# A change to a kernel

A Trainium2 kernel in raw Bass. Each change is traced through the code before it is run; then its result is given, and at the end why.

## The inputs

From the reference program:

~~~python
D_MODEL = 1024
BATCH = 1
SEQ = 1024
DEPTH = 1
ML_WIDTH = D_MODEL // 2
ML_HEADS = 4
ML_HEAD_DIM = ML_WIDTH // ML_HEADS
ML_CHUNK = 128
G_WIDTH = D_MODEL // 4
G_HEADS = 4
G_HEAD_DIM = G_WIDTH // G_HEADS
G_CHUNK = 128
C_WIDTH = D_MODEL // 4
C_GROUPS = 4
CONV_WIDTH = 31
MIX_WIDTH = ML_WIDTH + G_WIDTH + C_WIDTH
P_IN = 4 * ML_WIDTH + 2 * ML_HEADS + 2 * G_WIDTH + 2 * C_WIDTH
N_EXPERTS = 16
N_GROUPS = 4
EXPERTS_PER_GROUP = N_EXPERTS // N_GROUPS
TOP_K = 2
D_EXPERT = D_MODEL // 2
DEEPNORM_ALPHA = (2.0 * DEPTH) ** 0.25
DEEPNORM_BETA = (8.0 * DEPTH) ** -0.25
LN_EPS = 1e-5
kernel_name = "hybrid_mlstm_gmlp_conv_groupmoe_deepnorm"
~~~

The reference program's inputs, by name, type and shape:

~~~text
x: float32 [1, 1024, 1024]
w_in: float32 [1, 1024, 3080]
b_in: float32 [1, 3080]
mlstm_norm_w: float32 [1, 512]
gmlp_norm_w: float32 [1, 256]
gmlp_norm_b: float32 [1, 256]
gmlp_ws: float32 [1, 4, 128, 128]
gmlp_bs: float32 [1, 4, 128]
conv_w: float32 [1, 31, 256]
conv_b: float32 [1, 256]
conv_norm_w: float32 [1, 256]
conv_norm_b: float32 [1, 256]
w_out: float32 [1, 1024, 1024]
ln1_w: float32 [1, 1024]
ln1_b: float32 [1, 1024]
router_w: float32 [1024, 16]
router_b: float32 [16]
w_gate: float32 [1, 16, 1024, 512]
w_up: float32 [1, 16, 1024, 512]
w_down: float32 [1, 16, 512, 1024]
ln2_w: float32 [1, 1024]
ln2_b: float32 [1, 1024]
~~~

## The kernel

This version passes the check below. Parts that the changes do not touch are left out, as marked.

~~~python
from contextlib import ExitStack
import concourse.bass as bass
import numpy as np
from concourse import mybir
F32 = mybir.dt.float32
F32R = mybir.dt.float32r
I32 = mybir.dt.int32
BF16 = mybir.dt.bfloat16
ALU = mybir.AluOpType
AF = mybir.ActivationFunctionType
AX = mybir.AxisListType
P = 128
D = 1024
SEQ = 1024
KC = D // P
T = SEQ // P
# ... lines 17 to 23 left out
NE = 16
NG = 4
EG = NE // NG
DE = 512
FC = DE // P
ALPHA = 2.0 ** 0.25
LN_EPS = 1e-5
ML_EPS = 1e-6
# ... lines 32 to 38 stand in the diff
C_GV = C_GU + GW
C_CA = C_GV + GW
GROUPS = [(C_GATE, 2 * HEADS + GW), (C_GV, GW), (C_CA, 2 * CW), (C_Q, MLW), (C_K, MLW), (C_V, MLW), (C_O, MLW)]
JOBS = 8
# ... lines 43 to 48 stand in the diff
        self.c, self.n, self.r, self.b = c, n, r, n % 2
    def plus(self, d):
        n = self.n + d
        return Chunk(self.c + d, n, self.r + (n // 2 - self.n // 2))
def chunk_steps(eng, step, own=None):
# ... lines 54 to 78 left out
    def link(self, ins):
        self.eng.wait_ge(self.sem, self.done(ins))
# ... lines 81 to 85 left out
def hybrid_kernel(nc, x, w_in, b_in, mlstm_norm_w, gmlp_norm_w, gmlp_norm_b, gmlp_ws, gmlp_bs,
# ... lines 87 to 89 left out
    with ctx:
        def sb(name, shape, dt=F32):
            return ctx.enter_context(nc.sbuf_tensor(name, shape, dt))
        def sem(name):
            return ctx.enter_context(nc.semaphore(name))
# ... lines 95 to 97 left out
        out_tiles = out[0].rearrange("(t p) n -> t p n", p=P)
# ... lines 99 to 103 left out
        k_dram = dram("k_scratch", (SEQ, MLW))
        v_dram = dram("v_scratch", (SEQ, MLW))
        og_dram = dram("og_scratch", (SEQ, MLW))
        hb_dram = dram("hb_scratch", (SEQ, GW))
        q_dram = dram("q_scratch", (P, HEADS, SEQ))
        nm_dram = dram("nm_scratch", (T * HEADS, P))
        x1_dram = dram("x1_scratch", (P + SEQ, D))
        acc_dram = dram("sum_scratch", (P + SEQ, D))
        gate_dram = dram("gate_scratch", (P + SEQ, NE))
# ... lines 113 to 121 left out
        arena = sb("arena", [P, 12352 + 2048])
        stage = arena[:, 0:12288].rearrange("p (s n) -> p s n", s=UNITS)
# ... lines 124 to 130 left out
        def at(phase, *shape):
            n = int(np.prod(shape))
            o = used[phase]
            used[phase] = o + n
            assert used[phase] <= NF, (phase, used[phase])
            v = work[:, o:o + n]
            if len(shape) == 2:
                v = v.rearrange("p (a b) -> p a b", a=shape[0])
            elif len(shape) == 3:
                v = v.rearrange("p (a b c) -> p a b c", a=shape[0], b=shape[1])
            return v
        ident = sb("ident", [P, P])
        tri = sb("tri", [P, P])
        ones = sb("ones", [P, P])
        small = sb("small", [P, SMALL])
        small_used = [0]
        def sm(*shape):
            n = int(np.prod(shape))
            o = small_used[0]
            small_used[0] = o + n
            assert o + n <= SMALL, o + n
            v = small[:, o:o + n]
            if len(shape) == 2:
                v = v.rearrange("p (a b) -> p a b", a=shape[0])
            elif len(shape) == 3:
                v = v.rearrange("p (a b c) -> p a b c", a=shape[0], b=shape[1])
            return v
        NC_ = T * HEADS
        uS = sm(NC_)
        w4 = sm(4, NC_)
        logits = sm(T, NE)
        cols = sm(80)
# ... lines 163 to 166 left out
        slot = sm(2, T)
        st_a = sm(T, 6)
        mv_a = sm(T, 2)
        rs_a = sm(T)
        st_b = sm(HEADS, 6)
        mv_b = sm(HEADS, 2)
        rs_b = sm(HEADS)
        den = sm(HEADS)
# ... lines 175 to 182 stand in the diff
        i_desc = sm(NE)
        i_thr = sm(T - 1)
        i_tok = sm(1)
        tok1 = sb("tile_tokens", [P, 1], I32)[:, :]
        tok_gate = sb("tile_gates", [P, 1], I32)[:, :]
        tok_out = sb("tile_sums", [P, 1], I32)[:, :]
        parts = sb("slot_parts", [P, 2, 2, T], I32)
# ... lines 190 to 195 stand in the diff
        mlw = at("a", MLW)
        gnw = at("a", 2, GW)
        wsT = at("a", HEADS, P)
        ev = at("a", 4, 512)
# ... lines 200 to 239 left out
        ones_bf = whole[:, 2 * T * (P + 64) + T * NE:2 * T * (P + 64) + T * NE + P]
# ... lines 241 to 245 left out
        more_than = at("c", NE, T - 1)
        partf = at("c", 2, 2, T)
        hot_tile = at("c", 2 * T, 32)
        tok_sum = at("c", 64)
# ... lines 250 to 255 stand in the diff
        first_sum = at("c", 2)
        hot_first = hot_hi.rearrange("p i n -> p (i n)").rearrange("p (t n) -> p t n", n=P)
        used["d"] = 3072
        sil = at("d", DE)
        hid = at("d", DE)
        xe = at("d", D)
        ys = at("d", D)
        ln2 = at("d", 2, D)
        psum = ctx.enter_context(nc.psum_tensor("banks", [P, 8, 512], F32))
        def bank(i):
            return psum[:, i, :]
# ... lines 267 to 280 left out
        st_full = [sem(f"stage{i}_loaded") for i in range(UNITS)]
# ... lines 282 to 289 left out
        dve_own, act_own = sem("dve_own"), sem("act_own")
# ... lines 291 to 303 left out
        fin_std = sem("ln2_deviation")
# ... lines 305 to 319 left out
        xw_hi, xw_lo, xw_used = sem("expert_hi"), sem("expert_lo"), sem("expert_units_used")
        idx_ready, xe_in, xeT_ps, xe_hi, xe_lo = (
            sem(n) for n in ("tile_tokens_ready", "rows_gathered", "rows_transposed", "rows_hi", "rows_lo"))
# ... lines 323 to 326 left out
        gates_ready, gates_out, gate_idx_ready, gate_in, sum_index_ready, out_idx_ready, acc_done = (
            sem(n) for n in ("gates_ready", "gates_stored", "gate_tokens_ready", "gates_gathered", "sum_index_ready",
                             "tile_sums_ready", "sums_complete"))
        gate_ps, up_ps, sil_sb, hid_sb, hidT_ps, hr_hi, hr_lo, y_ps, y_sb, y_out = (
            sem(n) for n in ("gate_ready", "up_ready", "silu_ready", "hidden_ready", "hidden_transposed", "hidden_hi",
                             "hidden_lo", "down_ready", "down_copied", "down_stored"))
        fin_stats, bias_ready, fin_diag, fin_ps, out_ready, stored = (
            sem(n) for n in ("ln2_stats", "bias_parts_ready", "ln2_scales_ready", "result_summed", "result_ready", "stored"))
        block = ctx.enter_context(nc.Block())
        waits_passed = sem("waits_passed")
        def wait_apart(eng, signal, count):
            eng.wait_ge(signal, count)
            eng.sem_inc(waits_passed, 1)
# ... lines 340 to 348 left out
        BEFORE = [staged_count(n) // 16 for n in (32, 33, 34, 35, 20, 21, 22, 23)] + [2] * 4
        O_BANK = (2, 3, 4, 2, 3, 4, 6, 7)
        def unit_source(e, u):
            if u < 8:
                return (gate_v, up_v)[u // 4][bass.ds(e, 1), :, 2 * (u % 4):2 * (u % 4) + 2, :].rearrange("e p k n -> p (e k) n")
            a, f = divmod(u - 8, 2)
            return down_v[bass.ds(e, 1), :, a, f, :].rearrange("e p n -> p (e n)")
# ... lines 356 to 361 left out
        def wait_unit_used(eng, u, e, g):
            if u % 4 == 3:
                eng.wait_ge((gate_ps, up_ps, y_ps)[u // 4], (2 * g + 2) if u // 4 == 1 else (g + 1))
            else:
                eng.wait_ge(xw_used, e * 9 + (u // 4) * 3 + u % 4 + 1)
        def each_tile(eng, regs, body, own=None):
            g_reg, low, high = (eng.alloc_register(f"{regs}_{n}") for n in ("tile", "counts", "later_counts"))
            eng.reg_mov(g_reg, 0)
            for i, reg in enumerate((low, high)):
                eng.reg_mov(reg, eng.value_load(ntiles[0:1, i:i + 1], min_val=0, max_val=WORD))
            if own:
                own.settle()
            def one(e, last, more):
                if own:
                    own.settle()
                body(e, eng.snap(g_reg, min_val=0, max_val=TILES_MAX - 1), last, more)
                if own:
                    own.settle()
                eng.reg_add(g_reg, g_reg, 1)
            def expert(e, more):
                extra = eng.snap(eng.snap(low) & (T - 1), min_val=0, max_val=T - 1)
                eng.reg_mov(low, (eng.snap(low) >> 3) + ((eng.snap(high) & (T - 1)) << 21))
                eng.reg_mov(high, eng.snap(high) >> 3)
                with eng.If(extra > 0):
                    with eng.Fori(0, extra):
                        one(e, False, more)
                one(e, True, more)
            with eng.Fori(0, NE - 1) as i:
                expert(eng.snap(i, min_val=0, max_val=NE - 2), True)
            expert(NE - 1, False)
            if own:
                own.settle()
            return eng.snap(g_reg, min_val=NE, max_val=TILES_MAX)
        def load_unit(sp, e, u):
            sp.dma_start(unit_slot(u), unit_source(e, u)).then_inc(st_full[u], 16)
        def sp_experts(sp):
            sp.wait_ge(lg_ps, PRIMED + T)
            sp.wait_ge(x1_out, PRIMED + 32 * T)
            for u in range(8, UNITS):
                load_unit(sp, 0, u)
            sp.wait_ge(gates_ready, 1)
            sp.dma_start(gate_dram[P:P + SEQ, :].rearrange("(t p) e -> p t e", p=P), rt[:, 2]).then_inc(gates_out, 16)
            with sp.Fori(1, NE) as i:
                e = sp.snap(i, min_val=1, max_val=NE - 1)
                for u in range(UNITS):
                    sp.wait_ge(xw_lo, UNITS * (e - 1) + u + 1)
                    load_unit(sp, e, u)
            sp.wait_ge(xw_lo, UNITS * NE)
# ... lines 410 to 421 stand in the diff
        bias_sum = arena[0:3, 9728 + D:9728 + 2 * D]
        scales = [sil[:, i * P:(i + 1) * P] for i in range(2)]
        def pool_experts(pool, own):
            def gather(j):
                pool.wait_ge(xe_in, 16 * j)
                pool.tensor_copy(tok1, tok[:, bass.ds(j, 1)]).then_inc(idx_ready, 1)
                pool.wait_ge(xeT_ps, j)
                wait_apart(pool, idx_ready, j)
                pool.indirect_dma_start(out=xe, out_offset=None, in_=x1_dram,
                                        in_offset=bass.IndirectOffsetOnAxis(ap=tok1, axis=0)).then_inc(xe_in, 16)
            def gather_gates(j, first=False):
                if not first:
                    pool.wait_ge(gate_in, 16 * j)
                pool.tensor_copy(tok_gate, tok[:, bass.ds(j, 1)]).then_inc(gate_idx_ready, 1)
                wait_apart(pool, gate_idx_ready, j + 1)
                pool.indirect_dma_start(out=gate_rows, out_offset=None, in_=gate_dram,
                                        in_offset=bass.IndirectOffsetOnAxis(ap=tok_gate, axis=0)).then_inc(gate_in, 16)
            def add_rows(g):
                pool.wait_ge(y_out, ADDED + 16 * g)
                pool.tensor_copy(tok_out, tok_sums[:, bass.ds(g, 1)]).then_inc(out_idx_ready, 1)
                pool.wait_ge(y_sb, PRIMED + g + 1)
# ... lines 443 to 454 stand in the diff
            pool.indirect_dma_start(out=xe, out_offset=None, in_=x1_dram,
                                    in_offset=bass.IndirectOffsetOnAxis(ap=tok1, axis=0)).then_inc(xe_in, 16)
            pool.wait_ge(tok_ready, 1)
            gather(1)
            pool.wait_ge(gates_out, 16)
            gather_gates(0, True)
            for i, src in enumerate((ln2_w[0], ln2_b[0])):
                pool.dma_start(ln2[:, i, :], src.partition_broadcast(P)).then_inc(y_out, 16)
# ... lines 463 to 472 stand in the diff
            flat = disp.rearrange("p t e -> p (t e)")
            pe.matmul(bank(0)[:, 0:n], stri, flat, start=True, stop=False)
            for j in range(1, T):
                pe.matmul(bank(0)[:, j * NE:n], ones_bf, flat[:, 0:n - j * NE], start=False, stop=(j == T - 1))
            for t in range(T):
                last = pe.matmul(bank(1)[:, 0:NE], ones_bf, disp[:, t, :], start=(t == 0), stop=(t == T - 1))
# ... lines 479 to 483 left out
            def transpose_rows(j):
                pe.wait_ge(xe_in, j * 16 + 16)
                for k in range(KC):
                    last = pe.transpose(psum[:, 4 + k // 4, (k % 4) * P:(k % 4 + 1) * P], xe[:, k:D:KC], ident[:, :])
                last.then_inc(xeT_ps, 1)
            def transpose_hidden(g, a):
                pe.wait_ge(hid_sb, 2 * g + a + 1)
                for f in range(2):
                    last = pe.transpose(bank(hidT_bank[a])[:, f * P:(f + 1) * P], hid[:, a * DH2 + f:(a + 1) * DH2:2], ident[:, :])
                last.then_inc(hidT_ps, 1)
            def body(e, g, last_tile, more):
                pe.wait_ge(xe_lo, g + 1)
                for k in range(KC):
                    if k % 2 == 0:
                        pe.wait_ge(xw_lo, e * UNITS + k // 2 + 1)
                    for i, (hx, hw) in enumerate(PASSES):
                        last = pe.matmul(bank(0), XR[:, hx, k, :], wg[:, hw, k, :], start=(k == 0 and i == 0), stop=(k == KC - 1 and i == 2))
                    if last_tile and k % 2 == 1 and k < KC - 1:
                        last.then_inc(xw_used, 1)
                last.then_inc(gate_ps, 1)
                for a in range(2):
                    for k in range(KC):
                        if a == 0 and k % 2 == 0:
                            pe.wait_ge(xw_lo, e * UNITS + 4 + k // 2 + 1)
                        if a == 1 and k == KC // 2:
                            transpose_hidden(g, 0)
                        for i, (hx, hw) in enumerate(PASSES):
                            last = pe.matmul(bank(up_bank[a])[:, 0:DH2], XR[:, hx, k, :], wu[:, hw, k, a * DH2:(a + 1) * DH2],
                                             start=(k == 0 and i == 0), stop=(k == KC - 1 and i == 2))
# ... lines 513 to 519 stand in the diff
                    if f % 2 == 0:
                        pe.wait_ge(hr_lo, 2 * g + f // 2 + 1)
                    pe.wait_ge(xw_lo, e * UNITS + 8 + f + 1)
                    for i, (hx, hw) in enumerate(PASSES):
                        for half in range(2):
                            last = pe.matmul(bank(2 + half), HR[:, hx, f, :], wd[:, hw, f, half * 512:half * 512 + 512],
                                             start=(f == 0 and i == 0), stop=(f == FC - 1 and i == 2))
                    if last_tile and f < FC - 1:
                        last.then_inc(xw_used, 1)
                last.then_inc(y_ps, 1)
            pe.wait_ge(xe_in, 16)
            for k in range(KC):
                last = pe.transpose(psum[:, 4 + k // 4, (k % 4) * P:(k % 4 + 1) * P], xe[:, k:D:KC], ident[:, :])
                if k == KC // 2 - 1:
                    last.then_inc(first_T, 1)
            last.then_inc(xeT_ps, 1)
            pe.wait_ge(hot_ready, 1)
            for i in range(2 * T):
                last = pe.matmul(bank(2)[:, 0:64], hot_lo[:, i, :], hot_hi[:, i, :], start=(i == 0), stop=(i == 2 * T - 1))
            last.then_inc(tok_ps, 1)
            pe.wait_ge(ntiles_ready, 1)
# ... lines 541 to 554 stand in the diff
            if before:
                wait_unit_used(act, u, *before)
            act.activation(unit_split(u, 0), unit_slot(u), AF.Copy).then_inc(xw_hi, 1)
        def expert_lo(dve, e, u, count):
            dve.wait_ge(xw_hi, count)
            dve.tensor_tensor(unit_split(u, 1), unit_slot(u), unit_split(u, 0).bitcast(F32), ALU.subtract).then_inc(xw_lo, 1)
        def act_experts(act, own):
# ... lines 562 to 565 left out
            for u in range(4, UNITS):
                split_hi(0, u, None)
            def rows_hi(j):
                act.wait_ge(xeT_ps, j + 1)
                act.activation(XR[:, 0], psum[:, 4:6, :].rearrange("p a (k n) -> p (a k) n", n=P), AF.Copy).then_inc(xe_hi, 1)
            for half, transposed, signal in ((0, first_T, first_hi), (1, xeT_ps, xe_hi)):
                act.wait_ge(transposed, 1)
                act.activation(XR[:, 0, half * 4:half * 4 + 4, :], bank(4 + half).rearrange("p (k n) -> p k n", n=P), AF.Copy).then_inc(signal, 1)
            def hidden_hi(g, a):
                act.wait_ge(hidT_ps, 2 * g + a + 1)
                act.activation(HR[:, 0, 2 * a:2 * a + 2], bank(hidT_bank[a])[:, 0:DH2].rearrange("p (f n) -> p f n", f=2), AF.Copy).then_inc(hr_hi, 1)
            def body(e, g, last_tile, more):
                def split(*units):
                    if last_tile and more:
                        for u in units:
                            split_hi(e + 1, u, (e, g))
                act.wait_ge(gate_ps, g + 1)
                act.activation(sil, bank(0), AF.Silu).then_inc(sil_sb, 1)
                split(0, 1)
                hidden_hi(g, 0)
# ... lines 586 to 591 stand in the diff
                act.wait_ge(y_ps, g + 1)
                act.wait_ge(y_out, ADDED + g * 16)
                act.wait_ge(gate_in, g * 16 + 16)
                act.activation(ys, psum[:, 2:4, :].rearrange("p a n -> p (a n)"), AF.Copy,
                               scale=gate_rows[:, bass.ds(e, 1)]).then_inc(y_sb, 1)
# ... lines 597 to 611 stand in the diff
            def grp(v):
                return v.rearrange("p t (g e) -> p (t g) e", g=NG)
            def over(v, n):
                return v.unsqueeze(2).to_broadcast([P, T, n])
            dve.wait_ge(rt_exp, 1)
# ... lines 617 to 625 left out
            def first_max(dst, src, desc, n):
                own.link(dve.tensor_reduce(mx, src, AX.X, ALU.max))
                own.link(dve.tensor_tensor(dst, src, over(mx, n), ALU.is_equal))
                own.link(dve.tensor_tensor(dst, dst, desc.unsqueeze(1).to_broadcast([P, T, n]), ALU.mult))
                own.link(dve.tensor_reduce(mx, dst, AX.X, ALU.max))
                own.link(dve.tensor_tensor(dst, dst, over(mx, n), ALU.is_equal))
# ... lines 632 to 638 left out
            own.link(dve.tensor_scalar(gsel, gsel, 1.0, -NEG, ALU.subtract, ALU.mult))
# ... lines 640 to 650 left out
            dve.tensor_tensor(hot_first, i_lo.unsqueeze(1).to_broadcast([P, T, P]), over(first_key, P), ALU.is_equal).then_inc(first_hot_ready, 1)
# ... lines 652 to 654 left out
            dve.scalar_tensor_tensor(tok1, first_sum[:, 1:2], float(P), first_sum[:, 0:1], ALU.mult, ALU.add).then_inc(first_tok_ready, 1)
# ... lines 656 to 658 left out
            dve.scalar_tensor_tensor(rtv(2), rtv(2), 1.0 / ALPHA, over(mx, NE), ALU.mult, ALU.mult).then_inc(gates_ready, 1)
# ... lines 660 to 662 left out
            own.link(dve.tensor_scalar(cnt[:, 2, :], cnt[:, 1, :], 1.0, float(P), ALU.add, ALU.mult))
            own.link(dve.memset(cnt[:, 4, :], 0.0))
            own.link(dve.tensor_tensor_scan(cnt[:, 3, :], cnt[:, 2, :], cnt[:, 4, :], 0.0, ALU.add, ALU.add))
            own.link(dve.tensor_tensor(cnt[:, 4, :], cnt[:, 3, :], cnt[:, 2, :], ALU.subtract))
# ... lines 667 to 670 left out
            own.link(dve.tensor_scalar(parts[:, 0], sloti[:, :, :], P - 1, None, ALU.bitwise_and))
            own.link(dve.tensor_scalar(parts[:, 1], sloti[:, :, :], 7, None, ALU.logical_shift_right))
            own.link(dve.tensor_copy(partf, parts[:, :, :, :]))
            dve.tensor_tensor(hot_lo, i_lo.unsqueeze(1).to_broadcast([P, 2 * T, P]),
                              partf[:, 0].rearrange("p a t -> p (a t)").unsqueeze(2).to_broadcast([P, 2 * T, P]), ALU.is_equal)
            own.link(dve.tensor_tensor(hot_tile, i_lo[:, 0:32].unsqueeze(1).to_broadcast([P, 2 * T, 32]),
                                       partf[:, 1].rearrange("p a t -> p (a t)").unsqueeze(2).to_broadcast([P, 2 * T, 32]), ALU.is_equal))
# ... lines 678 to 685 left out
            for half, copied, signal in ((0, first_hi, first_lo), (1, xe_hi, xe_lo)):
                dve.wait_ge(copied, 1)
                dve.tensor_tensor(XR[:, 1, half * 4:half * 4 + 4, :], bank(4 + half).rearrange("p (k n) -> p k n", n=P),
                                  XR[:, 0, half * 4:half * 4 + 4, :].bitcast(F32), ALU.subtract).then_inc(signal, 1)
            dve.wait_ge(tok_ps, 1)
            own.link(dve.tensor_copy(tok_sum, bank(2)[:, 0:64]))
# ... lines 692 to 698 stand in the diff
                dve.wait_ge(xe_hi, j + 1)
                dve.tensor_tensor(XR[:, 1], psum[:, 4:6, :].rearrange("p a (k n) -> p (a k) n", n=P), XR[:, 0].bitcast(F32),
                                  ALU.subtract).then_inc(xe_lo, 1)
            for u in range(4, UNITS):
                split_lo(0, u)
            dve.wait_ge(ntiles_ready, 1)
            def hidden(g, a):
                half = slice(a * DH2, (a + 1) * DH2)
                dve.wait_ge(up_ps, 2 * g + a + 1)
                dve.wait_ge(sil_sb, g + 1)
                dve.tensor_tensor(hid[:, half], sil[:, half], bank(up_bank[a])[:, 0:DH2], ALU.mult).then_inc(hid_sb, 1)
            def hidden_lo(g, a):
# ... lines 711 to 721 stand in the diff
                hidden(g, 1)
# ... lines 723 to 755 stand in the diff
                sp.dma_start(stage[:, t, :], x_tiles[t]).then_inc(st_full[t], 16)
            load_x_tile(0)
            n = 0
            for c0, width in GROUPS:
                for u in range(4):
# ... lines 761 to 764 left out
                    sp.dma_start(staged_unit(n)[:, 0:2 * width].rearrange("p (k n) -> p k n", k=2),
                                 win_v[:, 2 * u:2 * u + 2, c0:c0 + width]).then_inc(st_full[staged_slot(n)], 16)
# ... lines 767 to 770 left out
            def load_wout(ks):
                for k in ks:
                    sp.dma_start(stage[:, WOUT_SLOT[k], :], wout_v[k]).then_inc(st_full[WOUT_SLOT[k]], 16)
# ... lines 774 to 776 left out
            for rows_out in (x1_dram, acc_dram):
# ... lines 778 to 780 left out
            def load_kqv(ch):
                c, b = ch.c, ch.b
                rng = bass.ds(c * P, P)
# ... lines 784 to 786 left out
            def load_nm(ch):
                sp.dma_start(nm[ch.b], nm_dram[bass.ds(ch.c * HEADS, HEADS), :].partition_broadcast(P)).then_inc(nm_in[ch.b], 16)
            def load_og_hb(ch):
                b, rng = ch.b, bass.ds(ch.c * P, P)
                sp.dma_start(hbin[b], hb_dram[rng, :]).then_inc(og_hb_in[b], 16)
                sp.dma_start(og[b], og_dram[rng, :].rearrange("p (h n) -> p h n", h=HEADS)).then_inc(og_hb_in[b], 16)
            def load_x(ch):
                sp.dma_start(xin[ch.b], x[0][bass.ds(ch.c * P, P), :]).then_inc(x_in[ch.b], 16)
            def store_x1(ch):
                sp.wait_ge(x1_ready, ch.c + 1)
                for rows_out in (x1_dram, acc_dram):
                    sp.dma_start(rows_out[bass.ds(P + ch.c * P, P), :], x1s).then_inc(x1_out, 16)
# ... lines 799 to 847 left out
        def _(pool):
            own = Links(pool, sem("pool_own"), "pool_links")
            for s in (lg_read, x1_out, x1T_ps, lg_ps, y_sb):
                pool.sem_inc(s, PRIMED)
            pool.memset(ones[:, :], 1.0)
            own.link(pool.memset(ident[:, :], 0.0))
            pool.affine_select(out=ident[:, :], in_=ident[:, :], compare_op=ALU.not_equal, fill=1.0, base=0,
# ... lines 855 to 857 left out
            for i in range(NE // 2):
                pool.memset(place[:, i:i + 1], float(T ** i))
# ... lines 860 to 873 left out
            def weigh_v(ch):
# ... lines 875 to 878 left out
                pool.tensor_tensor(vw, vau[b], w4[:, 0, bass.ds(ch.c * HEADS, HEADS)].unsqueeze(2).to_broadcast([P, HEADS, DH + 1]),
# ... lines 880 to 922 left out
        def _(pe):
            pe.wait_ge(made, 2)
            def transpose_x(t):
                pe.wait_ge(st_full[t], 16)
# ... lines 927 to 929 left out
                for k in range(KC):
                    last = pe.transpose(psum[:, b + k // 4, (k % 4) * P:(k % 4 + 1) * P], stage[:, t, k:D:KC], ident[:, :])
                last.then_inc(xt_ready, 1)
            def group(g, width, features, turn=0, first=False, jobs=range(JOBS)):
                for j in jobs:
# ... lines 935 to 937 left out
                    for k in range(KC):
                        if j == 0 and k % 2 == 0:
                            pe.wait_ge(w_lo, g * 4 + k // 2 + 1)
                        for i, (hx, hw) in enumerate(PASSES):
                            if features:
                                f, half = (j // 2 + turn) % 4, j % 2
                                last = pe.matmul(b, wc[:, hw, k, f * P:(f + 1) * P], xT[:, hx, k, half * 512:half * 512 + 512],
# ... lines 945 to 958 left out
            for h in range(HEADS):
                pe.transpose(bank(4)[:, h * P:(h + 1) * P], wsl[:, h, :], ident[:, :])
            pe.wait_ge(small_in, 16 * SMALL_LOADS)
            pe.transpose(bank(5)[:, 0:80], packed, ident[0:80, 0:80]).then_inc(ws_ready, 1)
# ... lines 963 to 968 left out
            pe.transpose(bank(5)[0:NC_, 128:256], uS, ident[:, :])
            pe.transpose(bank(5)[0:NC_, 256:384], gt[:, 6, :], ident[:, :]).then_inc(g_uT, 1)
            group(3, GROUPS[3][1], True)
            pe.wait_ge(g_cm, 1)
            pe.transpose(bank(5)[:, 384:384 + NC_], gT[0:NC_, 0, :], ident[0:NC_, 0:NC_])
            pe.transpose(bank(5)[0:1, 448:448 + NC_], gT[0:NC_, 1, 0:1], ident[0:NC_, 0:NC_]).then_inc(g_back, 1)
# ... lines 975 to 1001 left out
            pe.transpose(bank(5)[0:NC_, 0:P], gt[:, 0, :], ident[:, :]).then_inc(g_nmT, 1)
            def channel_sums(src, signal):
                for half in range(2):
                    for f in range(2):
                        last = pe.matmul(bank(6 + half), ones[:, :], src[:, f, half * 512:half * 512 + 512], start=(f == 0), stop=(f == 1))
# ... lines 1007 to 1011 left out
            def transpose_k(ch):
# ... lines 1013 to 1015 left out
                for h in range(HEADS):
                    last = pe.transpose(bank(0)[:, h * P:(h + 1) * P], kin[ch.b][:, h, :], ident[:, :])
# ... lines 1018 to 1024 left out
            def numerators(ch):
# ... lines 1026 to 1034 left out
                for h in range(HEADS):
                    o = (h % 2) * (DH + 1)
                    pe.matmul(psum[:, 4 + h // 2, o:o + DH + 1], qin[b][:, h, :], C[:, h, :], start=True, stop=True)
                for h in range(HEADS):
                    o = (h % 2) * (DH + 1)
                    last = pe.matmul(psum[:, 2 + h // 2, o:o + DH + 1], nm[b][:, h, :], vau[b][:, h, :], start=True, stop=True)
                last.then_inc(ii_ps, 1)
            def state_products(ch):
                pe.wait_ge(vw_sb, ch.c + 1)
                pe.wait_ge(inter_sb, ch.c + 1)
                for h in range(HEADS):
                    o = (h % 2) * (DH + 1)
                    last = pe.matmul(psum[:, 4 + h // 2, o:o + DH + 1], kin[ch.b][:, h, :], vw[:, h, :], start=True, stop=True)
                last.then_inc(state_ps, 1)
            def out_projection(ch, half, ks):
                if half == 0:
                    pe.wait_ge(xr_lo, ch.c + 1)
                if ch.n == 0 and ks[0] == 0:
                    pe.wait_ge(proj_read, 7 * JOBS - 1 + half)
                if ks[0] == 0 and ch.n >= 1:
                    pe.wait_ge(y_summed, 2 * ch.c - 1 + half)
                for k in ks:
                    if ch.n == 0 and half == 0:
                        pe.wait_ge(w_lo, 28 + k + 1)
                    for i, (hx, hw) in enumerate(PASSES):
                        last = pe.matmul(bank(6 + half), XRb[ch.b][:, hx, k, :], wo[:, hw, k, half * 512:half * 512 + 512],
# ... lines 1061 to 1063 left out
            def transpose_x1(ch):
# ... lines 1065 to 1074 left out
                for k in range(KC):
# ... lines 1076 to 1078 left out
                    last = pe.transpose(psum[:, 2 + k // 4, (k % 4) * P:(k % 4 + 1) * P], x1s[:, k * P:(k + 1) * P], ident[:, :])
# ... lines 1080 to 1090 left out
            def transpose_h(ch):
# ... lines 1092 to 1096 left out
                for h in range(HEADS):
                    pe.transpose(bank(0)[:, h * P:(h + 1) * P], ha[:, h, :], ident[:, :])
                for k in range(2):
                    last = pe.transpose(bank(1)[:, k * P:(k + 1) * P], hbin[ch.b][:, k * P:(k + 1) * P], ident[:, :])
# ... lines 1101 to 1149 left out
        def _(act):
            own = Links(act, act_own, "act_links")
            def x_hi(t):
                act.wait_ge(xt_ready, t + 1)
                b = 4 + 2 * (t % 2)
                act.activation(xT[:, 0, :, t * P:(t + 1) * P], psum[:, b:b + 2, :].rearrange("p a (k n) -> p (a k) n", n=P),
                               AF.Copy).then_inc(xt_hi, 1)
            def split_hi(g, u):
                n, width = 4 * g + u, GROUPS[g][1]
                act.wait_ge(st_full[staged_slot(n)], staged_count(n))
# ... lines 1160 to 1163 left out
                act.activation(wc[:, 0, 2 * u:2 * u + 2, 0:width],
                               staged_unit(n)[:, 0:2 * width].rearrange("p (k n) -> p k n", k=2), AF.Copy).then_inc(w_hi, 1)
# ... lines 1166 to 1170 left out
            for g in range(2):
# ... lines 1172 to 1179 left out
                if g == 0:
                    own.link(act.activation(gt[:, 0, :].rearrange("p (t h) -> p t h", t=T), gates[:, :, HEADS:2 * HEADS], AF.Abs))
                    own.link(act.activation(gt[:, 0, :], gt[:, 0, :], AF.Exp, scale=-1.0))
                    act.activation(gt[:, 1, :], gt[:, 0, :], AF.Ln, bias=1.0).then_inc(g_ln, 1)
# ... lines 1184 to 1188 left out
            own.link(act.activation(rs_a, mv_a[:, :, 1], AF.Ln, bias=LN_EPS))
# ... lines 1190 to 1202 left out
            act.activation(gT[0:NC_, 2, :], bank(5)[0:NC_, 0:P], AF.Copy).then_inc(g_nm, 1)
            def copy_kT(ch):
                act.wait_ge(kT_ps, ch.c + 1)
                act.activation(kT, bank(0).rearrange("p (h n) -> p h n", h=HEADS), AF.Copy).then_inc(kT_sb, 1)
# ... lines 1207 to 1215 left out
            own.link(act.activation(cv[:, 0, :], psum[:, 6:8, :].rearrange("p a n -> p (a n)"), AF.Ln, scale=1.0 / CW, bias=LN_EPS))
            act.activation(cv[:, 0, :], cv[:, 0, :], AF.Exp, scale=-0.5).then_inc(cv_rstd, 1)
            def split_wout(ks):
                for k in ks:
                    s = WOUT_SLOT[k]
                    act.wait_ge(st_full[s], 16 * BEFORE[s])
# ... lines 1222 to 1225 left out
                    act.activation(wo[:, 0, k, :], stage[:, s, :], AF.Copy).then_inc(w_hi, 1)
            def decays(ch):
                act.wait_ge(nm_masked, ch.c + 1)
                for h in range(HEADS):
                    v = nm[ch.b][:, h, :]
                    last = act.activation(v, v, AF.Exp, bias=uS[:, bass.ds(ch.c * HEADS + h, 1)])
                last.then_inc(e_sb, 1)
            def scale_inter(ch):
# ... lines 1234 to 1236 left out
                for h in range(HEADS):
                    o = (h % 2) * (DH + 1)
                    last = act.activation(num[:, h, :], psum[:, 4 + h // 2, o:o + DH + 1], AF.Copy,
                                          scale=w4[:, 2, bass.ds(ch.c * HEADS + h, 1)])
                last.then_inc(inter_sb, 1)
            def deviation(dst, var, eps, stats, count, signal):
                act.wait_ge(stats, count)
                act.activation(dst, var, AF.Sqrt, bias=eps).then_inc(signal, 1)
            def copy_x1T(ch):
                if ch.n == T - 1:
                    act.wait_ge(x1T_half_ps, 1)
                    act.wait_ge(lg_ps, PRIMED + ch.c)
                    act.activation(x1T[:, 0:512], bank(2), AF.Copy).then_inc(x1T_half, 1)
                    act.wait_ge(x1T_ps, PRIMED + ch.c + 1)
                    act.activation(x1T[:, 512:D], bank(3), AF.Copy).then_inc(x1T_sb, 1)
# ... lines 1252 to 1254 left out
                act.activation(x1T, psum[:, 2:4, :].rearrange("p a n -> p (a n)"), AF.Copy).then_inc(x1T_sb, 1)
            def split_h(ch):
# ... lines 1257 to 1260 left out
                act.activation(hi[:, 0:4, :], bank(0).rearrange("p (h n) -> p h n", h=HEADS), AF.Copy)
                act.activation(hi[:, 4:6, :], bank(1)[:, 0:256].rearrange("p (h n) -> p h n", h=2), AF.Copy)
                act.activation(hi[:, 6:8, :], acc[:, :, bass.ds(ch.c * P, P)], AF.Copy).then_inc(xr_hi, 1)
            def step(ch):
# ... lines 1265 to 1271 left out
                if n >= 2:
                    deviation(rs_c, mv_c[:, 1:2], LN_EPS, r_stats, ch.c - 1, r_std)
# ... lines 1274 to 1298 left out
            for f in range(2):
                last = act.activation(acc[:, f, :], acc[:, f, :], AF.Silu, scale=convc[:, 1, f:f + 1], bias=convc[:, 2, f:f + 1])
# ... lines 1301 to 1308 left out
        def _(dve):
            own = Links(dve, dve_own, "dve_links")
            own.link(dve.memset(gT[:, 2, :], 0.0))
            def x_lo(t):
                dve.wait_ge(xt_hi, t + 1)
                b = 4 + 2 * (t % 2)
                dve.tensor_tensor(xT[:, 1, :, t * P:(t + 1) * P], psum[:, b:b + 2, :].rearrange("p a (k n) -> p (a k) n", n=P),
                                  xT[:, 0, :, t * P:(t + 1) * P].bitcast(F32), ALU.subtract).then_inc(xt_lo, 1)
            def split_lo(g, u):
                n, width = 4 * g + u, GROUPS[g][1]
                dve.wait_ge(w_hi, n + 1)
                dve.tensor_tensor(wc[:, 1, 2 * u:2 * u + 2, 0:width],
                                  staged_unit(n)[:, 0:2 * width].rearrange("p (k n) -> p k n", k=2),
                                  wc[:, 0, 2 * u:2 * u + 2, 0:width].bitcast(F32), ALU.subtract).then_inc(w_lo, 1)
# ... lines 1323 to 1332 left out
            for g in range(2):
                for t in range(T):
# ... lines 1335 to 1348 left out
                    if g == 1 and t == 3:
                        dve.wait_ge(g_ln, 1)
                        dve.scalar_tensor_tensor(tab(2), f_pre, 0.0, tab(1), ALU.min, ALU.subtract).then_inc(g_logf, 1)
# ... lines 1352 to 1356 left out
            def gv_statistics():
                for t in range(T):
                    dve.wait_ge(act_done, T + t + 1)
                    own.link(dve.bn_stats(st_a[:, t, :], gvs[:, t, :]))
                    last = dve.bn_aggr(mv_a[:, t, :], st_a[:, t, :])
                last.then_inc(gv_stats, 1)
            def gate_sums():
# ... lines 1364 to 1366 left out
                own.link(dve.tensor_tensor(uS.rearrange("p (t h) -> p t h", t=T), i_pre, tab(3), ALU.subtract))
                dve.tensor_tensor(gt[:, 6, :], gt[:, 4, :], uS, ALU.add).then_inc(g_u, 1)
            for j in range(JOBS):
# ... lines 1370 to 1373 left out
                f, half = (j // 2 + 2) % 4, j % 2
                dve.wait_ge(proj_done, n + 1)
                if f >= 2:
                    dve.tensor_scalar(acc[:, f - 2, half * 512:half * 512 + 512], bank(j % 4), bq_fm[:, 4 + f:5 + f], None,
                                      ALU.add).then_inc(proj_read, 1)
                else:
                    dve.wait_ge(act_done, 2 * T + 4)
                    dve.scalar_tensor_tensor(cpad[:, f, TAPS - 1 + half * 512:TAPS - 1 + half * 512 + 512], bank(j % 4),
                                             bq_fm[:, 4 + f:5 + f], acc[:, f, half * 512:half * 512 + 512],
# ... lines 1383 to 1387 left out
            def tap(i):
                for f in range(2):
                    if i == 0:
                        last = dve.tensor_scalar(acc[:, f, :], cpad[:, f, 0:SEQ], convw[:, f, 0:1], convc[:, 0, f:f + 1], ALU.mult, ALU.add)
# ... lines 1392 to 1437 left out
            def split_wout(ks):
                for k in ks:
                    dve.wait_ge(w_hi, 28 + k + 1)
                    dve.tensor_tensor(wo[:, 1, k, :], stage[:, WOUT_SLOT[k], :], wo[:, 0, k, :].bitcast(F32), ALU.subtract).then_inc(w_lo, 1)
# ... lines 1442 to 1485 left out
            for g in range(3, 7):
                for j in range(JOBS):
# ... lines 1488 to 1501 left out
                    for _ in range(2 if j % 2 else 1):
                        if taps < TAPS:
# ... lines 1504 to 1506 left out
                            if taps == TAPS:
                                dve.wait_ge(dve_own, tapped)
                                dve.sem_inc(taps_done, 1)
# ... lines 1510 to 1548 left out
            def residual1(ch, half):
                v = xin[ch.b][:, half * 512:half * 512 + 512]
                dve.wait_ge(x_in[ch.b], 16 * ch.r + 16)
                dve.wait_ge(y_half, 2 * ch.c + half + 1)
                dve.scalar_tensor_tensor(v, v, ALPHA, bank(6 + half), ALU.mult, ALU.add).then_inc(y_summed, 1)
            def half_statistics1(ch, half):
                dve.wait_ge(y_summed, 2 * ch.c + half + 1)
                return dve.bn_stats(st_c[:, half, :], xin[ch.b][:, half * 512:half * 512 + 512])
            def statistics1(ch):
                wait_apart(dve, dve_own, own.done(half_statistics1(ch, 1)))
                dve.bn_aggr(mv_c, st_c).then_inc(r_stats, 1)
# ... lines 1560 to 1564 left out
            def scale1(ch):
# ... lines 1566 to 1572 left out
                else:
                    for half, signal in ((slice(0, 512), x1_half), (slice(512, D), x1_ready)):
                        dve.scalar_tensor_tensor(x1s[:, half], v[:, half], rs_c, ln1[:, 1, half], ALU.mult, ALU.add).then_inc(signal, 1)
            def read_logits(ch):
                dve.wait_ge(lg_ps, PRIMED + ch.c + 1)
                dve.tensor_copy(logits[:, bass.ds(ch.c, 1), :], bank(2)[:, 0:NE].unsqueeze(1)).then_inc(lg_read, 1)
# ... lines 1579 to 1645 left out
~~~

## The check

Each version is built for the chip and then run in the instruction-level simulator with its race detector on. The run must end, and the outputs must be finite and agree with the reference within bounds. A version can fail by a data race, a semaphore race, a deadlock, NaN or inf, wrong values, a read of memory that it has not written, or a refusal by the build. The simulator fills memory that was never written with NaN and refuses most reads of bytes that still belong to an earlier tile. The race detector takes semaphore waits and drains, with what follows from them, as order. Queue order serves between TensorE's matmuls and transposes, except in the row-tile case below; on another engine it does not order a compute instruction's write after an earlier compute instruction's read, whatever the distance. It also counts as data races, when nothing orders them, two engines on one PSUM bank and 32-partition quadrant, reads included; two matmuls from different row tiles of one tiling mode into one bank and quadrant; and two Pool instructions in which different Q7 cores both read or both write the same 16 partitions, the cores being counted from each operand's start partition. A wait on an engine's compute instruction covers its earlier compute instructions. Most reads of SBUF or PSUM bytes last written under another tensor's name are refused, padding included.

## Change 1, to the kernel above

~~~diff
--- before.py
+++ after.py
@@ -32,7 +32,7 @@
 KSCALE = DH ** -0.5
 NEG = -1.0e30
 TILES_MAX = (2 * SEQ + NE * (P - 1)) // P
-SMALL = 1160
+SMALL = 1163
 UNITS = 12
 C_Q, C_K, C_V, C_O, C_GATE = 0, MLW, 2 * MLW, 3 * MLW, 4 * MLW
 C_GU = C_GATE + 2 * HEADS
@@ -43,6 +43,8 @@
 DH2 = DE // 2
 PASSES = ((0, 0), (1, 0), (0, 1))
 PRIMED = 1
+LAST_ROWS = 4
+NOWHERE = 8192
 ADDED = 32
 class Chunk:
     def __init__(self, c, n, r):
@@ -175,8 +177,8 @@
         st_c = sm(2, 6)
         mv_c = sm(2)
         rs_c = sm(1)
-        mv_f = sm(T, 2)
-        rs_f = sm(T)
+        mv_f = sm(T + 1, 2)
+        rs_f = sm(T + 1)
         gate_rows = sm(NE)
         rb = sm(NE)
         i_lo = sm(P)
@@ -190,6 +192,7 @@
         sloti = sb("slot_index", [P, 2, T], I32)
         tok = sb("token_index", [P, 33], I32)
         tok_sums = sb("sum_index", [P, 32], I32)
+        tok_rows = parts[:, :, :, :].rearrange("p a b t -> p (a b t)")
         ntiles = sb("extra_tiles", [1, 3], I32)
         place = sm(NE // 2)
         b_tm = at("a", 5, 512)
@@ -250,6 +253,7 @@
         packing = at("c", 2, NE // 2)[0:1]
         packed_sum = at("c", 2)[0:1]
         unused = at("c", 32)
+        nowhere = at("c", 32)
         first_ids = at("c", T).bitcast(BF16).rearrange("p (t i) -> p t i", i=2)
         others = at("c", T)
         first_key = at("c", T)
@@ -410,12 +414,17 @@
             sp.wait_ge(acc_done, 1)
             for t in range(T):
                 sp.dma_start(final(t), acc_dram[P + t * P:P + (t + 1) * P, :]).then_inc(st_full[t], 16)
-            for t in range(T):
-                sp.wait_ge(out_ready, t + 1)
-                sp.dma_start(out_tiles[t], final(t)).then_inc(stored, 16)
+            for i in range(T + 1):
+                if i != LAST_ROWS:
+                    sp.wait_ge(out_ready, i + 1)
+                    sp.dma_start(out_tiles[token_tile(i)], result_rows(i)).then_inc(stored, 16)
             sp.wait_ge(stored, 16 * T)
         def final(t):
             return arena[:, t * D:(t + 1) * D]
+        def token_tile(i):
+            return i - (i > LAST_ROWS)
+        def result_rows(i):
+            return ys if i == LAST_ROWS else final(token_tile(i))
         bias_rows = whole[0:3, 0:D]
         bias_part = [arena[0:3, 8192 + i * 512:8192 + (i + 1) * 512].bitcast(BF16) for i in range(3)]
         bias_rest = arena[0:3, 9728:9728 + D]
@@ -443,12 +452,22 @@
                 wait_apart(pool, out_idx_ready, g + 1)
                 pool.indirect_dma_start(out=acc_dram, out_offset=bass.IndirectOffsetOnAxis(ap=tok_out, axis=0), in_=ys,
                                         in_offset=None, compute_op=ALU.add).then_inc(y_out, 16)
+            def gather_sums(g):
+                wait_apart(pool, y_out, ADDED + 16 * g)
+                pool.sem_inc(acc_done, 1)
+                pool.tensor_copy(tok_out, tok_sums[:, bass.ds(g, 1)]).then_inc(out_idx_ready, 1)
+                wait_apart(pool, xe_in, 16 * g + 32)
+                wait_apart(pool, out_idx_ready, g + 1)
+                pool.indirect_dma_start(out=xe, out_offset=None, in_=acc_dram,
+                                        in_offset=bass.IndirectOffsetOnAxis(ap=tok_out, axis=0)).then_inc(xe_in, 16)
+                pool.tensor_copy(tok1, tok_rows[:, bass.ds(g, 1)]).then_inc(idx_ready, 1)
             def body(e, g, last, more):
                 if more or not last:
                     gather(g + 2)
-                add_rows(g)
-                if more or not last:
+                    add_rows(g)
                     gather_gates(g + 1)
+                else:
+                    gather_sums(g)
             pool.wait_ge(x1_out, PRIMED + 32 * T)
             pool.wait_ge(rows_filled, 48)
             pool.wait_ge(first_tok_ready, 1)
@@ -463,10 +482,12 @@
             pool.wait_ge(sum_index_ready, 1)
             pool.wait_ge(ntiles_ready, 1)
             total = each_tile(pool, "pool", body)
-            pool.wait_ge(xe_in, total * 16 + 16)
-            wait_apart(pool, xeT_ps, total + 1)
+            pool.wait_ge(out_ready, LAST_ROWS + 1)
+            pool.wait_ge(stored, 16 * T)
+            wait_apart(pool, idx_ready, total + 1)
+            pool.indirect_dma_start(out=out[0], out_offset=bass.IndirectOffsetOnAxis(ap=tok1, axis=0), in_=ys, in_offset=None,
+                                    bounds_check=SEQ - 1, oob_is_err=False).then_inc(y_out, 16)
             wait_apart(pool, y_out, ADDED + total * 16)
-            pool.sem_inc(acc_done, 1)
         def pe_experts(pe):
             pe.wait_ge(dispatch_ready, 1)
             n = T * NE
@@ -513,7 +534,8 @@
                         if a == 1 and last_tile and k % 2 == 1 and k < KC - 1:
                             last.then_inc(xw_used, 1)
                     last.then_inc(up_ps, 1)
-                transpose_rows(g + 1)
+                if more or not last_tile:
+                    transpose_rows(g + 1)
                 transpose_hidden(g, 1)
                 pe.wait_ge(y_sb, PRIMED + g)
                 for f in range(FC):
@@ -541,14 +563,15 @@
             pe.wait_ge(xw_lo, 4)
             each_tile(pe, "pe", body)
             pe.wait_ge(bias_ready, 1)
-            for t in range(T):
-                if t >= 3:
-                    pe.wait_ge(out_ready, t - 2)
+            for i in range(T + 1):
+                b = (4, 6, 0)[i % 3]
+                if i >= 3:
+                    pe.wait_ge(out_ready, i - 2)
                 for half in range(2):
-                    pe.matmul(bank(2 * (t % 3) + half), ones_bf[0:3, :], bias_rows[:, half * 512:half * 512 + 512], start=True, stop=False)
-                pe.wait_ge(fin_diag, t + 1)
+                    pe.matmul(bank(b + half), ones_bf[0:3, :], bias_rows[:, half * 512:half * 512 + 512], start=True, stop=False)
+                pe.wait_ge(fin_diag, i + 1)
                 for half in range(2):
-                    last = pe.matmul(bank(2 * (t % 3) + half), scales[t % 2], final(t)[:, half * 512:half * 512 + 512], start=False, stop=True)
+                    last = pe.matmul(bank(b + half), scales[i % 2], result_rows(i)[:, half * 512:half * 512 + 512], start=False, stop=True)
                 last.then_inc(fin_ps, 1)
         def expert_hi(act, e, u, before):
             act.wait_ge(st_full[u], (e + (BEFORE[u] + 1)) * 16)
@@ -586,6 +609,8 @@
                 split(2)
                 hidden_hi(g, 1)
                 split(3)
+                if last_tile and not more:
+                    return
                 act.wait_ge(up_ps, 2 * g + 2)
                 rows_hi(g + 1)
                 split(4, 5, 6, 7)
@@ -597,15 +622,16 @@
                 split(8, 9, 10, 11)
             act.wait_ge(ntiles_ready, 1)
             each_tile(act, "act", body, own)
-            def result(t):
-                act.wait_ge(fin_ps, t + 1)
-                act.activation(final(t), psum[:, 2 * (t % 3):2 * (t % 3) + 2, :].rearrange("p a n -> p (a n)"), AF.Copy).then_inc(out_ready, 1)
-            for t in range(T):
-                act.wait_ge(fin_stats, t + 1)
-                act.activation(rs_f[:, t:t + 1], mv_f[:, t, 1:2], AF.Sqrt, bias=LN_EPS / ALPHA ** 2).then_inc(fin_std, 1)
-                if t > 0:
-                    result(t - 1)
-            result(T - 1)
+            def result(i):
+                b = (4, 6, 0)[i % 3]
+                act.wait_ge(fin_ps, i + 1)
+                act.activation(result_rows(i), psum[:, b:b + 2, :].rearrange("p a n -> p (a n)"), AF.Copy).then_inc(out_ready, 1)
+            for i in range(T + 1):
+                act.wait_ge(fin_stats, i + 1)
+                act.activation(rs_f[:, i:i + 1], mv_f[:, i, 1:2], AF.Sqrt, bias=LN_EPS / ALPHA ** 2).then_inc(fin_std, 1)
+                if i > 0:
+                    result(i - 1)
+            result(T)
         def dve_experts(dve, own):
             def rtv(i):
                 return rt[:, i]
@@ -692,7 +718,9 @@
             dve.scalar_tensor_tensor(tok[:, 0:32], tok_sum[:, 32:64], float(P), tok_sum[:, 0:32], ALU.mult, ALU.add).then_inc(tok_ready, 1)
             dve.wait_ge(tok_ready, 1)
             own.link(dve.tensor_scalar(unused, tok[:, 0:32], 0.0, i_tok, ALU.is_equal, ALU.mult))
-            dve.tensor_tensor(tok_sums[:, :], tok[:, 0:32], unused, ALU.add).then_inc(sum_index_ready, 1)
+            dve.tensor_tensor(tok_sums[:, :], tok[:, 0:32], unused, ALU.add)
+            own.link(dve.tensor_scalar(nowhere, tok[:, 0:32], 0.0, float(NOWHERE), ALU.is_equal, ALU.mult))
+            dve.scalar_tensor_tensor(tok_rows[:, :], tok[:, 0:32], -float(P), nowhere, ALU.add, ALU.add).then_inc(sum_index_ready, 1)
             def split_lo(e, u):
                 expert_lo(dve, e, u, e * UNITS + u + 1)
             def rows_lo(j):
@@ -711,11 +739,25 @@
                 dve.wait_ge(hr_hi, 2 * g + a + 1)
                 dve.tensor_tensor(HR[:, 1, 2 * a:2 * a + 2], bank(hidT_bank[a])[:, 0:DH2].rearrange("p (f n) -> p f n", f=2),
                                   HR[:, 0, 2 * a:2 * a + 2].bitcast(F32), ALU.subtract).then_inc(hr_lo, 1)
+            def split_bias():
+                dve.wait_ge(xw_lo, UNITS * NE)
+                dve.wait_ge(y_out, ADDED)
+                b, b_rest = ln2[0:3, 1, :], bias_rest
+                own.link(dve.tensor_copy(bias_part[0], b))
+                own.link(dve.tensor_tensor(b_rest, b, bias_part[0], ALU.subtract))
+                own.link(dve.tensor_copy(bias_part[1], b_rest))
+                own.link(dve.tensor_tensor(b_rest, b_rest, bias_part[1], ALU.subtract))
+                own.link(dve.tensor_copy(bias_part[2], b_rest))
+                own.link(dve.tensor_scalar(bias_sum, bias_part[0], ident[0:3, 0:1], None, ALU.mult))
+                own.link(dve.scalar_tensor_tensor(bias_sum, bias_part[1], ident[0:3, 1:2], bias_sum, ALU.mult, ALU.add))
+                dve.scalar_tensor_tensor(bias_rows, bias_part[2], ident[0:3, 2:3], bias_sum, ALU.mult, ALU.add).then_inc(bias_ready, 1)
             def body(e, g, last_tile, more):
                 def split(*units):
                     if last_tile and more:
                         for u in units:
                             split_lo(e + 1, u)
+                if last_tile and not more:
+                    split_bias()
                 hidden(g, 0)
                 split(0)
                 hidden_lo(g, 0)
@@ -723,33 +765,34 @@
                 split(1)
                 hidden_lo(g, 1)
                 split(2, 3)
-                rows_lo(g + 1)
+                if more or not last_tile:
+                    rows_lo(g + 1)
                 split(4, 5, 6, 7, 8, 9, 10, 11)
-            each_tile(dve, "dve", body, own)
-            dve.wait_ge(y_out, ADDED)
-            b, b_rest = ln2[0:3, 1, :], bias_rest
-            own.link(dve.tensor_copy(bias_part[0], b))
-            own.link(dve.tensor_tensor(b_rest, b, bias_part[0], ALU.subtract))
-            own.link(dve.tensor_copy(bias_part[1], b_rest))
-            own.link(dve.tensor_tensor(b_rest, b_rest, bias_part[1], ALU.subtract))
-            own.link(dve.tensor_copy(bias_part[2], b_rest))
-            own.link(dve.tensor_scalar(bias_sum, bias_part[0], ident[0:3, 0:1], None, ALU.mult))
-            own.link(dve.scalar_tensor_tensor(bias_sum, bias_part[1], ident[0:3, 1:2], bias_sum, ALU.mult, ALU.add))
-            dve.scalar_tensor_tensor(bias_rows, bias_part[2], ident[0:3, 2:3], bias_sum, ALU.mult, ALU.add).then_inc(bias_ready, 1)
-            for t in range(T):
-                dve.wait_ge(st_full[t], 16 * (BEFORE[t] + NE + 1))
-                for i in range(2):
-                    last = dve.bn_stats(st_c[:, i, :], final(t)[:, i * 512:(i + 1) * 512])
+            total = each_tile(dve, "dve", body, own)
+            for i in range(T + 1):
+                v = result_rows(i)
+                if i == LAST_ROWS:
+                    dve.wait_ge(acc_done, 1)
+                    wait_apart(dve, gate_in, total * 16)
+                    wait_apart(dve, xe_in, total * 16 + 32)
+                    wait_apart(dve, y_ps, total)
+                    own.link(dve.scalar_tensor_tensor(v, psum[:, 2:4, :].rearrange("p a n -> p (a n)"), gate_rows[:, NE - 1:NE], xe,
+                                                      ALU.mult, ALU.add))
+                else:
+                    t = token_tile(i)
+                    dve.wait_ge(st_full[t], 16 * (BEFORE[t] + NE + 1))
+                for half in range(2):
+                    last = dve.bn_stats(st_c[:, half, :], v[:, half * 512:(half + 1) * 512])
                 wait_apart(dve, dve_own, own.done(last))
-                dve.bn_aggr(mv_f[:, t, :], st_c).then_inc(fin_stats, 1)
-                dve.wait_ge(fin_stats, t + 1)
-                own.link(dve.scalar_tensor_tensor(final(t), final(t), mv_f[:, t, 0:1], ln2[:, 0, :], ALU.subtract, ALU.mult))
-                r = rs_f[:, t:t + 1]
-                dve.wait_ge(fin_std, t + 1)
+                dve.bn_aggr(mv_f[:, i, :], st_c).then_inc(fin_stats, 1)
+                dve.wait_ge(fin_stats, i + 1)
+                own.link(dve.scalar_tensor_tensor(v, v, mv_f[:, i, 0:1], ln2[:, 0, :], ALU.subtract, ALU.mult))
+                r = rs_f[:, i:i + 1]
+                dve.wait_ge(fin_std, i + 1)
                 own.link(dve.reciprocal(r, r))
-                if t >= 2:
-                    dve.wait_ge(fin_ps, t - 1)
-                dve.tensor_scalar(scales[t % 2], ident[:, :], r, None, ALU.mult).then_inc(fin_diag, 1)
+                if i >= 2:
+                    dve.wait_ge(fin_ps, i - 1)
+                dve.tensor_scalar(scales[i % 2], ident[:, :], r, None, ALU.mult).then_inc(fin_diag, 1)
         @block.sync
         def _(sp):
             def load_x_tile(t):
~~~

### Trace

1. The hunks, in order.
- `SMALL` 1160→1163; `LAST_ROWS = 4`, `NOWHERE = 8192`.
- `mv_f`, `rs_f` gain one entry each.
- `tok_rows`: a [P,32] view of `parts`; `nowhere`: 32 words in phase "c".
- SP stores skip i=4; `token_tile` and `result_rows` are added.
- Pool: `gather_sums` replaces `add_rows` on the last tile (`acc_done`, `tok_out`, `xe`, `xe_in`, `tok1`, `idx_ready`); the tail scatters `ys` into `out`.
- PE: no last `transpose_rows`; the final loop has nine trips on banks (4,6,0).
- ACT: the last body returns early; nine results.
- DVE: `tok_rows` is computed, `split_bias` moves into the last body, and trip 4 combines PSUM, gate and `xe` into `ys`.

2. Small space: `mv_f` grows by 2 and `rs_f` by 1, which is exactly 3. `nowhere` adds 128 bytes per partition to "c"; the full total of that phase cannot be formed, since lines 200 to 245 are left out.

3. Index tables. `parts` is [P,2,2,8], so `p (a b t)` gives 32 columns. Its old printed contents are read by `own.link(dve.tensor_copy(partf, ...))`, which is waited on, so overwriting is ordered. `tok_sums` lost its increment, but the later `tok_rows` instruction carries `sum_index_ready`, and a wait on an engine's compute instruction covers its earlier compute instructions. `nowhere` is linked before it is read. A used slot appears to hold 128+token, because rows are stored at `P + ch.c * P`; minus 128 gives 0..1023. A pad holds 0 and gives -128+8192=8064, above `bounds_check=SEQ-1`, so it is dropped with `oob_is_err=False`. Without `nowhere` a pad would be negative; with it, none is.

4. Counts of `xe_in`. Take total=16. The first gather makes 16, `gather(1)` 32; bodies g=0..14 issue j=2..16, reaching 16*17=272. At g=15 `gather_sums` waits 16*15+32=272, so no earlier gather is still writing `xe` or reading `tok1`. Its own gather makes 288, which is DVE's `total*16 + 32`. With total=31, the maximum, j reaches 31 of `tok`'s 33 columns and g=30 of 32.

5. Can the unused `gather(16)` or the sums gather overwrite `xe` under a transpose? `gather(16)` waits `xeT_ps` ≥16. PE does one initial set and j=1..15, so 16 arrive without the removed one. Body g=14 of PE supplies the sixteenth, and nothing in it waits for j=16. This closes both the overwrite and the hang.

6. `y_out` and `acc_done`. Fifteen adds give 32+240=272; `gather_sums` waits `ADDED + 16 * 15`=272 before `acc_done`, before rewriting `tok_out`, and before reading `acc_dram`. SP and the gather then only read that DRAM tensor. The final scatter makes 288, matched by the last wait. The completion semaphore is the order the Trainium skill's DMA page requires.

7. Earlier `acc_done`: could SP's loads into arena 0..8191 hit staging still in use? SP first passes `wait_ge(xw_lo, UNITS * NE)`=192, so both splits of all units have finished reading. This no longer depends on the last tile.

8. Index semaphores. `idx_ready` gets 16 increments from `gather(1..16)` and one from `gather_sums`: 17 = total+1. `out_idx_ready` reaches g+1=16. `gate_in`: the initial gather plus `gather_gates(1..15)` makes 256 = total*16. `gather_gates` still follows `add_rows`, whose `y_sb` wait covers ACT's read of `gate_rows`.

9. `split_bias` now runs before the last `hidden`. Its arena scratch is 8192..11775, staging slots 8 to 11; its `xw_lo` wait of 192 covers them. DVE has already issued all 192 splits, so there is no self-deadlock. `y_out` ≥32 covers `ln2`.
Does `bias_rows = whole[0:3, 0:D]` hit something that the last gate or up matmuls read? The layout is left out. `XR` cannot lie there: it is printed as written before the `tok_ps` wait, while PE may read `hot_lo`. The old code could write `bias_rows` while the last down products read `HR` and `wd`. The `ones_bf` offset puts 2*T*(P+64) + T*NE bf16 in front, consistent with hot data at the start. The printed lines show no overlap; `wu` cannot be fully excluded from them.

10. Links in the last body: it lies outside `Fori` and between `own.settle()` calls, so the new links run once and are not repeated by a loop. The body of `settle` is left out.

11. PSUM at the end. Banks 2,3 hold the last down product. Bias trips use 4,5 / 6,7 / 0,1 and avoid them throughout. Are those free at trip 0? The down loop passed `hr_lo` 2g+2, after DVE's reads of the up and hidden banks and ACT's reads; rows in 4,5 were read before `xe_lo` g+1. Trip 3 returns to 4,5 after `out_ready`≥1, trip 4 to 6,7 after ≥2, trip 8 to 0,1 after ≥6. Each is result(i-3).

12. Trip 4 on DVE: it waits `acc_done`, `gate_in`, `xe_in`, `y_ps`. The instruction has one PSUM tensor input, one SBUF tensor and a [P,1] SBUF scalar, all starting at partition 0; the VectorE and PSUM pages allow that. `ys`: its last DMA reader finished before `acc_done`, and ACT's last body returned before writing it. The write is linked before `bn_stats`.
The arithmetic is acc + gate·y with column `NE - 1`, which is right since the last tile is always expert 15, and its tokens are distinct.

13. Final loop: i=0..3 are tiles 0..3, i=4 is `ys`, i=5..8 are tiles 4..7. `st_c` is reused only after `fin_stats`. `scales[i % 2]` waits `fin_ps` i-1, thus for trip i-2. For i=0, `sil` was last read by `hidden`; `hr_hi` follows `hid_sb` through PE and ACT, so that read is over.
Cycle? ACT's sqrt i follows result(i-2), needing `fin_ps` i-1, hence `fin_diag` i-1, already given. Trip 4 needs `y_ps`=total, which PE signalled before the bias. No cycle.

14. Output: SP stores eight tiles, `stored`=128. Rows of last-tile tokens are incomplete there. Pool waits `out_ready` 5 and `stored` 128 before scattering, so complete rows land last. Pad rows gather pad sums; `rows_filled` 48 is waited on before, though the fills themselves are left out. Their results are dropped.

15. Weighing: no certain fault was met. The riskiest new access is the sums gather into `xe`, closed by `wait_apart(pool, xe_in, 16 * g + 32)` and DVE's wait at `total * 16 + 32`. Remaining doubt is the unseen layout under `bias_rows` and phase "c", now met earlier than before. The forecast is a pass.

Verdict before the run: it passes the check (chance of passing: 79 in 100).

### Result

The version passed the check.

## Why change 1 passed

A near version failed with a data race:

~~~text
RaceCondition: Single-core race (core 0)
WRITE(arena) without proper synchronization with prior op READ(arena) which is DVE instruction #912, but this WRITE is only synchronized with DVE instructions through #904.
Prior Instruction I-6511 : DVE TensorTensor wait:S[expert_hi]>=R[DVE_tmp_6508] out=[dt.float32r@split_weights_set+12288:[[24576, 128], [1, 1024]]] in=[dt.float32@arena_set+8192:[[14400, 128], [1, 1024]], dt.float32@split_weights_set+8192:[[24576, 128], [1, 1024]]] op=AluOpType.subtract  update:S[expert_lo]++1
[cut]
~~~

From that version to this one:

~~~diff
--- before.py
+++ after.py
@@ -741,4 +741,5 @@
                                   HR[:, 0, 2 * a:2 * a + 2].bitcast(F32), ALU.subtract).then_inc(hr_lo, 1)
             def split_bias():
+                dve.wait_ge(xw_lo, UNITS * NE)
                 dve.wait_ge(y_out, ADDED)
                 b, b_rest = ln2[0:3, 1, :], bias_rest
~~~

The easiest break was `split_bias`, which now runs at the start of the last tile's body. It writes `bias_part`, `bias_rest` and `bias_sum` into arena 8192..11775, inside the staging slots 8 to 11 that DVE's own `expert_lo` has just read. What keeps it right is `dve.wait_ge(xw_lo, UNITS * NE)`: 16 × 12 = 192 increments, so every split has finished reading.

The near version lacks only that line. Its message names as prior reader the DVE subtract from arena offset 8192, updating `expert_lo`, instruction #912, while the write is ordered only through #904. The writer is not named; likely it is `dve.tensor_copy(bias_part[0], b)`, whose first word is at 8192. `dve.wait_ge(y_out, ADDED)` says nothing of those splits.

The rule comes from the check's text and the message: on an engine other than TensorE, queue order does not order a compute instruction's write after an earlier compute instruction's read.

Before the change the block stood after `each_tile`. There the last `hidden_lo` had waited on `hr_hi`, which follows `hid_sb` from a DVE instruction later than all the splits, so the reads were covered.

On a chip. No chip run of this version is shown, and a pass in the simulator leaves that open.

The trace in hindsight. The forecast was right. Step 9 decided it: it placed the scratch in slots 8 to 11 and named the `xw_lo` wait of 192, the line whose absence fails the near version. 

Step 9 (`wu`, layout of `whole`), step 10 (`settle`), step 11 (`up_bank`, `hidT_bank`), step 14 (the fills) and the phase "c" total in step 2 rested on left-out lines. The pass settles for the checker that the build found space, that no race was found under `bias_rows`, and that the settles and fills sufficed on the run's inputs. Other tile counts, such as the maximum of 31, were not shown run.

To carry over. When a block that overwrites a staging buffer is moved earlier on the engine that reads that buffer, check that a semaphore wait still covers the engine's own last reads; VectorE queue order did not serve in this check.
